# A change to a kernel

A Trainium2 kernel in raw Bass. Each change is traced through the code before it is run; then its result is given, and at the end why.

## The inputs

From the reference program:

~~~python
D_MODEL = 1024
BATCH = 1
SEQ = 1024
DEPTH = 1
ATTN_HEADS = 8
ATTN_KV_HEADS = 2
ATTN_HEAD_DIM = 64
WINDOW = 128
ATTN_BLOCK = 128
NUM_BUCKETS = 32
MAX_DISTANCE = 128
GLA_HEADS = 4
GLA_DK = 64
GLA_DV = 128
GLA_GATE_RANK = 16
GLA_GATE_NORM = 16.0
GLA_CHUNK = 64
D_FF = 4 * D_MODEL
EPS = 1e-6
N_MOD = 6
ATTN_Q = ATTN_HEADS * ATTN_HEAD_DIM
ATTN_KV = ATTN_KV_HEADS * ATTN_HEAD_DIM
GLA_K = GLA_HEADS * GLA_DK
GLA_V = GLA_HEADS * GLA_DV
SPLIT_SIZES = (ATTN_Q, ATTN_KV, ATTN_KV, GLA_K, GLA_K, GLA_V, GLA_V, GLA_GATE_RANK)
SPLIT_POINTS = tuple(int(s) for s in np.cumsum(SPLIT_SIZES)[:-1])
D_IN = int(sum(SPLIT_SIZES))
D_MIX = ATTN_Q + GLA_V
kernel_name = "hybrid_swa_gla_adaln_layer"
_drawn_inputs = setup_inputs
def setup_inputs(seed: int = 0) -> dict:
    key = jax.random.key(seed)
    ks = jax.random.split(key, 14)
    nrm = jax.random.normal
    f32 = jnp.float32
    return {
        "x": nrm(ks[0], (BATCH, SEQ, D_MODEL), f32),
        "c": nrm(ks[1], (BATCH, D_MODEL), f32),
        "w_ada": nrm(ks[2], (DEPTH, D_MODEL, N_MOD * D_MODEL), f32) * (0.5 * D_MODEL ** -0.5),
        "b_ada": nrm(ks[3], (DEPTH, N_MOD * D_MODEL), f32) * 0.01,
        "w_in": nrm(ks[4], (DEPTH, D_MODEL, D_IN), f32) * D_MODEL ** -0.5,
        "w_gate_up": nrm(ks[5], (DEPTH, GLA_GATE_RANK, GLA_K), f32) * GLA_GATE_RANK ** -0.5,
        "b_gate": nrm(ks[6], (DEPTH, GLA_K), f32) * 0.1,
        "gla_norm_g": 1.0 + 0.01 * nrm(ks[7], (DEPTH, GLA_DV), f32),
        "attn_sinks": nrm(ks[8], (DEPTH, ATTN_HEADS), f32) * 0.5,
        "rel_bias": nrm(ks[9], (NUM_BUCKETS, ATTN_HEADS), f32) * 0.5,
        "w_out": nrm(ks[10], (DEPTH, D_MIX, D_MODEL), f32) * D_MIX ** -0.5,
        "w_mlp_in": nrm(ks[11], (DEPTH, D_MODEL, D_FF), f32) * D_MODEL ** -0.5,
        "w_mlp_out": nrm(ks[12], (DEPTH, D_FF, D_MODEL), f32) * D_FF ** -0.5,
        "final_norm_g": 1.0 + 0.01 * nrm(ks[13], (D_MODEL,), f32),
    }
def setup_inputs(seed=0):
    import zlib
    import numpy as np
    out = dict(_drawn_inputs(seed))
    spreads = {}
    factors = {'b_ada': 3.586,
     'b_gate': 7.848,
     'gla_norm_g': 8.0,
     'attn_sinks': 8.0,
     'rel_bias': 3.143,
     'final_norm_g': 5.525}
    for name, (base, spread) in spreads.items():
        noise = np.random.default_rng([zlib.crc32(name.encode()), seed]).standard_normal(out[name].shape)
        drawn = base * np.exp(spread * noise) if base else spread * noise
        out[name] = __import__('jax').numpy.asarray(drawn.astype(out[name].dtype))
    for name, factor in factors.items():
        out[name] = (out[name] * factor).astype(out[name].dtype)
    return out
~~~

## The kernel

This version passes the check below. Parts that the changes do not touch are left out, as marked.

~~~python
import numpy as np
import concourse.bass as bass
from concourse import mybir
from concourse.alu_op_type import AluOpType as ALU
F32 = mybir.dt.float32
F32R = mybir.dt.float32r
I32 = mybir.dt.int32
ACT = mybir.ActivationFunctionType
AX = mybir.AxisListType
ds = bass.ds
P = 128
D = 1024
T = 1024
KT = D // P
NT = T // P
HALF = 512
HEADS = 8
DH = 64
BUCKETS = 32
MAX_DISTANCE = 128
GLA_HEADS = 4
DK = 64
DV = 128
CHUNK = 64
RANK = 16
GATE_NORM = 16.0
EPS = 1e-6
FF = 4096
GROUP = 512
NG = FF // GROUP
NCH = T // CHUNK
Q0, K0, V0, QG0, KG0, VG0, GO0, Z0 = 0, 512, 640, 768, 1024, 1280, 1792, 2304
SLOT = 2048
LOWEST = -3.0e38
KIB = 1024
DGE_SCRATCH = 2048
SLOT_F, SLOT_T, SLOT_O, SLOT_M = 0, 5, 9, 13
G_N1 = 0
G_F = G_N1 + 16
G_N1_HALVES = (G_N1, G_N1 + 10)
G_F_FIRST = (G_N1 + 8, G_N1 + 18)
G_Z = G_F + 20
G_V = G_Z + 2
G_G = G_V + 2
G_T = G_G + 4
G_O = G_T + 16
G_N2 = G_O + 32
G_M = G_N2 + 16
G_N2_HALVES = (G_N2, G_N2 + 10)
G_M_FIRST = (G_N2 + 8, G_N2 + 18)
SLOT_LAST = SLOT_M + 4 * NG - 1
def bucket_of(dist):
    max_exact = BUCKETS // 2
    d = np.maximum(dist, 0)
    large = max_exact + (np.log(np.maximum(d, max_exact) / max_exact)
                         / np.log(MAX_DISTANCE / max_exact) * (BUCKETS - max_exact)).astype(np.int32)
    return np.where(d < max_exact, d, np.minimum(large, BUCKETS - 1)).astype(np.int32)
def constants():
    onehot = np.zeros((BUCKETS + 1, 384), np.float32)
    dist = 255 - np.arange(384)
    valid = (dist >= 0) & (dist < P)
    onehot[np.where(valid, bucket_of(dist), BUCKETS), np.arange(384)] = 1.0
    j, i = np.arange(P)[:, None], np.arange(P)[None, :]
    tri = ((j <= i) & (j // CHUNK == i // CHUNK)).astype(np.float32)
    return {"identity": np.eye(P, dtype=np.float32), "reversal": np.eye(P, dtype=np.float32)[::-1].copy(), "bucket_onehot": onehot, "chunk_causal": tri}
class Chain:
    def __init__(self, eng, sem):
        self.eng, self.sem, self.count, self.turn, self.per_turn = eng, sem, 0, None, 0
    def link(self, instruction):
        instruction.then_inc(self.sem, 1)
        self.count += 1
        if self.turn is None:
            self.eng.wait_ge(self.sem, self.count)
        else:
            self.eng.wait_ge(self.sem, self.turn * self.per_turn + self.count)
    def enter(self, turn, per_turn):
        self.turn, self.per_turn, self.start = turn, per_turn, self.count
    def leave(self, turns):
        assert self.count - self.start == self.per_turn, (self.count, self.start, self.per_turn)
        self.count = self.start + turns * self.per_turn
        self.turn = None
def build(nc, x, c, w_ada, b_ada, w_in, w_gate_up, b_gate, gla_norm_g, attn_sinks, rel_bias,
# ... lines 83 to 90 left out
    bias_rows = nc.dram_tensor("bias_rows", [HEADS, 384], F32, kind="Internal")
    base = DGE_SCRATCH + 128
    def at(kib, name, shape, dt=F32):
        return nc.alloc_sbuf_tensor_at(name, [P, *shape], dt, offset=base + int(kib * KIB))
    act_hi = at(0, "act_hi", [KT, T], F32R)
    act_lo = at(32, "act_lo", [KT, T], F32R)
    ada_w_first = at(0, "ada_w_first", [2 * KT, D])
    x_in = at(64, "x_in", [NT, D])
    x_nrm = at(96, "x_nrm", [NT, D])
    q_t = at(64, "q_t", [4, T])
    k_t = at(80, "k_t", [P + T])
    v_tok = at(84.5, "v_tok", [NT + 1, P])
    gq_t = at(89, "gq_t", [2, T])
# ... lines 104 to 115 left out
    prob = at(134, "prob", [HEADS, 2 * P])
# ... lines 117 to 120 left out
    bias = at(146, "bias", [HEADS, 2 * P])
# ... lines 122 to 144 left out
    def vec(n):
        taken[0] += n
        return small[:, taken[0] - n:taken[0]]
    c_in, c_exp, cond = vec(KT), vec(KT), vec(KT)
    ada_col = vec(6 * KT)
# ... lines 150 to 159 left out
    bank = [nc.alloc_psum_tensor(f"bank{i}", [P, 512], F32) for i in range(8)]
    def sem(name):
        return nc.alloc_semaphore(name)
# ... lines 163 to 165 left out
    s_zeros = sem("mask_and_state_zeros")
# ... lines 167 to 175 left out
    s_gated, s_hi, s_lo = (sem(n) for n in ("raw_gated", "slot_hi", "slot_lo"))
    s_full, s_free = sem("psum_full"), sem("psum_free")
# ... lines 178 to 182 left out
    s_act = sem("act_stage")
# ... lines 184 to 186 left out
    s_sg_e, s_sg, s_sg_full = sem("silu_exp"), sem("silu_ready"), sem("g_out_full")
    s_sc_full, s_sc_free, s_nm, s_exp, s_pn = (
        sem(n) for n in ("scores_full", "scores_read", "neg_max", "exps", "probs_ready"))
    s_pt_full, s_pt_a, s_pt_v = sem("probs_t_full"), sem("probs_t_by_scalar"), sem("probs_t_by_vector")
# ... lines 191 to 200 left out
    s_vch, s_sch, s_pool = sem("vector_own"), sem("scalar_own"), sem("pool_own")
# ... lines 202 to 207 left out
    LAND = 64
    block = nc.Block()
    with block:
# ... lines 211 to 213 left out
            def ada_first(part):
                for j in range(KT // 2):
                    sp.dma_start(ada_w_first[:, part * KT + 2 * j:part * KT + 2 * j + 2, :],
                                 w_ada_d[:, 2 * j:2 * j + 2, part * D:(part + 1) * D])\
                        .then_inc(s_ada_first[part * KT // 2 + j], 16)
            def fill(s, par, sources):
                if not isinstance(s, int) or s >= 2:
                    sp.wait_ge(s_lo, s - 1)
                for dst, src in sources(par):
                    sp.dma_start(dst, src).then_inc(s_raw[par], 16)
            def raw_k(par):
                return raw[:, par, :].rearrange("p (k c) -> p k c", k=KT)
            def q_columns(s):
                return lambda par: [(raw_k(par)[:, :, m * P + g * DH:m * P + g * DH + DH],
                                     w_in_d[:, :, Q0 + g * 256 + (2 * s + m) * DH:Q0 + g * 256 + (2 * s + m) * DH + DH])
                                    for m in range(2) for g in range(2)]
            def columns(w, c0, width=256):
                return lambda par: [(raw_k(par)[:, 2 * j:2 * j + 2, :], w[:, 2 * j:2 * j + 2, ds(c0, width)])
                                    for j in range(4)]
# ... lines 233 to 248 left out
            def out_rows(c0):
                def parts(par):
                    r = raw_k(par)
                    yield r[0:DH, 0:4, :], w_out_d[0:256, c0:c0 + 256].rearrange("(t p) n -> p t n", p=DH)
                    yield r[DH:P, 0:4, :], w_out_d[256:512, c0:c0 + 256].rearrange("(t p) n -> p t n", p=DH)
                    for j in range(2):
                        yield (r[:, 4 + 2 * j:6 + 2 * j, :],
                               w_out_d[512 + 256 * j:768 + 256 * j, c0:c0 + 256].rearrange("(t p) n -> p t n", p=P))
                return parts
            def down_rows(g, half):
                def parts(par):
                    for j in range(4):
                        yield (raw[:, par, j * 512:(j + 1) * 512],
                               w_down_d[ds(g * GROUP + j * P, P), half * 512:half * 512 + 512])
                return parts
# ... lines 264 to 282 left out
            def pair(g):
                for half in range(2):
                    fill(SLOT_M + 2 + 4 * g + half, (SLOT_M + half) % 2,
                         columns(w_up_d, (g + 1) * GROUP + 256 * half))
                for half in range(2):
                    fill(SLOT_M + 4 + 4 * g + half, (SLOT_M + half) % 2, down_rows(g, half))
# ... lines 289 to 300 left out
        def _(pool):
            pool.memset(ones[:, :], 1.0).then_inc(s_set, 1)
            pool.wait_ge(s_set, 1)
            pool.memset(rel_ext[BUCKETS:BUCKETS + 1, :], LOWEST).then_inc(s_set, 1)
            for part in range(2, 6):
                if part in gate_rows:
                    if part == 5:
                        pool.wait_ge(s_ada_sum, 1)
                    pool.dma_start(ada_b[0:1, :], b_ada[0:1, part * D:(part + 1) * D]).then_inc(s_ada_b, 16)
                if part == 2:
                    pool.wait_ge(s_x[NT - 1], 16)
                for k in range(KT):
                    j = (part - 2) * KT + k
                    if j >= 4:
                        pool.wait_ge(s_ada_used, 2 * KT + j - 3)
                    pool.dma_start(ada_w[:, j % 4, :], w_ada_d[:, k, part * D:(part + 1) * D])\
                        .then_inc(s_ada_w[j % 4], 16)
                if part == 2:
                    pool.wait_ge(s_rows, 1)
                    pool.dma_start(bias_rows.ap(), rows_sb).then_inc(s_rows_out, 16)
            pool.wait_ge(s_ada_used, 6 * KT)
            pool.dma_start(w_gate[0:RANK, :], w_gate_up[0]).then_inc(s_wg, 16)
            with nc.allow_non_contiguous_dma(reason="128 gains, one a partition"):
                pool.dma_start(gain_col, gla_norm_g[0].rearrange("(p a) -> p a", a=1)).then_inc(s_gn, 16)
            pool.wait_ge(s_gate_v, 10)
            pool.memset(a_mask[:, :, :], 0.0).then_inc(s_zeros, 1)
            pool.memset(state_a[:, :, :], 0.0).then_inc(s_zeros, 1)
            for n in range(NT):
                pool.wait_ge(s_g_copy, n + 1)
                pool.tensor_scalar(g_low[:, :], g_copy[:, :], -1.0, 0.0, ALU.mult, ALU.max).then_inc(s_pool, 1)
                pool.wait_ge(s_pool, n + 1)
                pool.wait_ge(s_sg_e, n + 1)
                pool.tensor_tensor(silu_g[:, :], silu_g[:, :], g_low[:, :], ALU.add).then_inc(s_sg_sum, 1)
                pool.wait_ge(s_sigmoid, n + 1)
                pool.tensor_tensor(silu_g[:, :], g_copy[:, :], silu_g[:, :], ALU.mult).then_inc(s_sg, 1)
        @block.tensor
        def _(pe):
            def act(part):
                return act_lo if part else act_hi
            def wsl(part, par):
                return (w_lo if part else w_hi)[:, par, :]
            def stationary_half(par, half, g, turned=None):
                for m in range(2):
                    if not isinstance(g, int) or g + m >= 4:
                        pe.wait_ge(s_free, g + m - 3)
                    n = 0
                    for k in range(KT):
                        if turned is not None and m == 0:
                            pe.wait_ge(s_free, turned + k)
                        for a, b in ((0, 0), (0, 1), (1, 0)):
                            w = wsl(a, par)[:, k * 256 + m * P:k * 256 + m * P + P]
# ... lines 352 to 356 left out
            def stationary_weights(s, par, g):
                pe.wait_ge(s_lo, s + 1)
                for half in range(2):
                    stationary_half(par, half, g + 2 * half)
# ... lines 361 to 377 left out
            def tok_act(a, k, t):
                return act(a)[:, k, t * P:(t + 1) * P]
# ... lines 380 to 398 left out
            def turn_half(src, half, g, nrm):
                pe.wait_ge(s_nrm, nrm)
                for k in range(KT):
                    if g + k >= 4:
                        pe.wait_ge(s_free, g + k - 3)
                    for t in range(4):
                        mm = pe.transpose(bank[(g + k) % 4][:, t * P:(t + 1) * P],
                                          src[:, 4 * half + t, k * P:(k + 1) * P], ident[:, :])
                    mm.then_inc(s_full, 1)
            def turn_and_first_slot(src, norms, halves, first, s, par):
                for half in range(2):
                    turn_half(src, half, halves[half], norms + half + 1)
                    if half == 0:
                        pe.wait_ge(s_lo, s + 1)
                    stationary_half(par, half, first[half], halves[half] + 1)
# ... lines 414 to 461 left out
            def tok(n):
                return slice(n * P, (n + 1) * P)
# ... lines 464 to 476 left out
            def attend(n):
                for g in range(2):
                    pe.wait_ge(s_pt_a, 2 * n + g + 1)
                    pe.wait_ge(s_pt_v, 2 * n + g + 1)
                for g in range(2):
                    for kb in range(2):
                        mm = pe.matmul(bank[2][g * DH:(g + 1) * DH, :], v_tok[:, n + kb, g * DH:(g + 1) * DH],
                                       prob_t[:, g, kb, :], start=(kb == 0), stop=(kb == 1))
                mm.then_inc(s_oa_full, 1)
            def out_turned(n):
                pe.wait_ge(s_og, n + 1)
                for h in range(GLA_HEADS):
                    mm = pe.transpose(bank[4][:, h * P:(h + 1) * P], gla_out[:, h, :], ident[:, :])
                mm.then_inc(s_gt_full, 1)
# ... lines 491 to 515 left out
                for tt in range(2):
                    mm = pe.transpose(bank[6][:, tt * P:(tt + 1) * P], gks_t[:, tt, tok(n)], ident[:, :])
                mm.then_inc(s_ks_full, 1)
            def out_cols(h, rows):
                return bank[(6, 4)[h % 2]][rows, h // 2 * P:(h // 2 + 1) * P]
            def g_out(n, part):
                if part == 0:
                    if n == 0:
                        pe.wait_ge(s_lo, SLOT_T + 4)
                    else:
                        pe.wait_ge(s_pt_v, 2 * n)
                i = 0
                for k in range(KT):
                    for a, b in ((0, 0), (0, 1), (1, 0)):
                        mm = pe.matmul(bank[3][:, part * 256:part * 256 + 256], tok_act(a, k, n),
                                       wsl(b, (SLOT_T + part) % 2)[:, k * 256:(k + 1) * 256],
                                       start=(i == 0), stop=(i == 3 * KT - 1))
                        i += 1
                mm.then_inc(s_sg_full, 1)
            def gla_out_of(n):
                pe.wait_ge(s_at, n + 1)
# ... lines 537 to 551 left out
                for ch, state in enumerate((state_a, state_b)):
                    if ch == 1:
                        pe.wait_ge(s_st_b, n + 1)
                    elif n > 0:
                        pe.wait_ge(s_st_a, n)
                    else:
                        pe.wait_ge(s_zeros, 2)
                    for h in range(GLA_HEADS):
                        r = slice((h % 2) * DK, (h % 2) * DK + DK)
                        mm = pe.matmul(out_cols(h, slice(ch * CHUNK, (ch + 1) * CHUNK)),
                                       gq_t[r, h // 2, n * P + ch * CHUNK:n * P + (ch + 1) * CHUNK], state[r, h // 2, :],
                                       start=False, stop=True, skip_group_check=True)
                mm.then_inc(s_go_full, 1)
            pe.wait_ge(s_free, G_O)
            pe.wait_ge(s_gate_v, 10)
            front(0, 0, first=True)
# ... lines 568 to 595 left out
            def hidden(buf):
                return lambda a, k, t: (hid_lo if a else hid_hi)[:, buf, k, t * P:(t + 1) * P]
            def up(g, s, base_group):
                for half in range(2):
                    stationary_weights(s + half, (SLOT_M + half) % 2, base_group + 4 * half)
            def down(g_buf, s, base_group):
                for half in range(2):
                    moving_weights(s + half, (SLOT_M + half) % 2, base_group + 8 * half, range(NT),
                                   hidden(g_buf), GROUP // P, 512)
            def pair(g, buf):
                up(g + 1, SLOT_M + 2 + 4 * g, G_M + 8 + 24 * g)
                down(buf, SLOT_M + 4 + 4 * g, G_M + 16 + 24 * g)
# ... lines 608 to 614 left out
        def _(v):
            own = Chain(v, s_vch)
            def gate_slot(s, par, row, kt, width):
                o = raw[:, par, :].rearrange("p (k c) -> p k c", k=kt)
                v.tensor_tensor(o, o, row.unsqueeze(1).broadcast_to([P, kt, width]), ALU.mult).then_inc(s_gated, 1)
            def gate_out_slot(s, par, row):
                o = raw[:, par, :].rearrange("p (k c) -> p k c", k=KT)
                rows = row.unsqueeze(1).broadcast_to([P, KT // 2, 256])
                v.tensor_tensor(o[:, 0:KT // 2], o[:, 0:KT // 2], rows, ALU.mult)
                v.scalar_tensor_tensor(o[:, KT // 2:KT], o[:, KT // 2:KT], gain_col, rows, ALU.mult, ALU.mult)\
                    .then_inc(s_gated, 1)
            def split_lo(s, par):
                v.wait_ge(s_hi, s + 1)
                v.tensor_tensor(w_lo[:, par, :], raw[:, par, :], w_hi[:, par, :], ALU.subtract).then_inc(s_lo, 1)
            def landed(par, count):
                v.wait_ge(s_raw[par], count)
            def full(g):
                v.wait_ge(s_full, g + 1)
            def newton(y, vv, t):
                own.link(v.tensor_tensor(t, y, y, ALU.mult))
                own.link(v.tensor_tensor(t, t, vv, ALU.mult))
                own.link(v.tensor_scalar(t, t, -0.5, 1.5, ALU.mult, ALU.add))
                own.link(v.tensor_tensor(y, y, t, ALU.mult))
            def ada_part(part):
# ... lines 639 to 658 left out
                if part in gate_rows:
                    v.wait_ge(s_ada_used, (part + 1) * KT)
                    v.wait_ge(s_ada_b, 16 if part == 2 else 32)
                    v.tensor_tensor(acc[0:1, :], acc[0:1, :], ada_b[0:1, :], ALU.add).then_inc(s_ada_sum, 1)
            def ada_column(part, nth):
                v.wait_ge(s_ada_full, nth)
                v.scalar_tensor_tensor(ada_col[:, part * KT:(part + 1) * KT], bank[4][:, part * KT:(part + 1) * KT],
                                       1.0 if part in (1, 4) else 0.0, b_col[:, part * KT:(part + 1) * KT],
                                       ALU.add, ALU.add).then_inc(s_ada_col, 1)
            def norm_var(half, norms):
                cols = slice(4 * half, 4 * half + 4)
                v.wait_ge(s_sq, norms + half + 1)
                v.tensor_scalar(var[:, cols], ssq[:, cols], 1.0 / D, EPS, ALU.mult, ALU.add).then_inc(s_var, 1)
            def norm_scale(src, dst, half, norms):
                cols = slice(4 * half, 4 * half + 4)
                v.wait_ge(s_root, norms + half + 1)
                newton(rstd[:, cols], var[:, cols], newt[:, cols])
                for t in range(4 * half, 4 * half + 4):
                    ins = v.tensor_scalar(dst[:, t, :], src[:, t, :], rstd[:, t:t + 1], None, ALU.mult)
                ins.then_inc(s_nrm, 1)
            def norm_lo(half, k, g, stages):
                v.wait_ge(s_act, stages + k + 1)
                v.tensor_tensor(act_lo[:, k, half * HALF:(half + 1) * HALF], bank[(g + k) % 4][:, :],
                                act_hi[:, k, half * HALF:(half + 1) * HALF], ALU.subtract).then_inc(s_free, 1)
            v.wait_ge(s_c_exp, 1)
            own.link(v.tensor_scalar(c_exp, c_exp, 1.0, None, ALU.add))
            own.link(v.reciprocal(c_exp, c_exp))
            own.link(v.tensor_tensor(cond, c_in, c_exp, ALU.mult))
            ada_part(0)
            split_lo(0, 0)
# ... lines 689 to 698 left out
            def features(s, half, g):
                for m in range(2):
                    full(g + m)
                    if s == 3:
                        dst = (k_t[:, P + half * HALF:P + (half + 1) * HALF] if m == 0 else
                               gks_t[:, 0, half * HALF:(half + 1) * HALF])
                    else:
                        buf, tile = dests[s][m]
                        dst = buf[:, tile, half * HALF:(half + 1) * HALF]
                    v.tensor_copy(dst, bank[2 * half + m][:, :]).then_inc(s_free, 1)
            for k in range(KT):
                norm_lo(0, k, G_N1_HALVES[0], 0)
                if k == 2:
                    norm_var(1, 0)
            norm_scale(x_in, x_nrm, 1, 0)
            split_lo(1, 1)
            v.wait_ge(s_rows_full, 1)
            v.tensor_copy(rows_sb, bank[7][0:HEADS, 0:384]).then_inc(s_rows, 1)
            v.wait_ge(s_nrm, 2)
            features(0, 0, G_F_FIRST[0])
            for k in range(KT):
                norm_lo(1, k, G_N1_HALVES[1], KT)
            features(0, 1, G_F_FIRST[1])
            split_lo(2, 0)
            v.memset(v_tok[:, 0, :], 0.0)
            ada_part(2)
            for s in range(1, 5):
                if s == 1:
                    v.wait_ge(s_zhi, 1)
                    v.tensor_tensor(z_lo[:, :, :], z_raw[:, :, :], z_hi[:, :, :], ALU.subtract).then_inc(s_zlo, 1)
                for half in range(2):
                    features(s, half, G_F + 4 * s + 2 * half)
# ... lines 731 to 735 left out
            for half in range(2):
                full(G_Z + half)
                v.tensor_copy(z_t[0:RANK, half * HALF:(half + 1) * HALF], bank[half][0:RANK, :]).then_inc(s_free, 1)
            for half in range(2):
                full(G_V + half)
                v.tensor_copy(v_tok[:, 1 + 4 * half:5 + 4 * half, :], bank[2 + half][:, :].rearrange("p (t d) -> p t d", t=4))\
                    .then_inc(s_free, 1)
            v.wait_ge(s_sink, 32)
            for tt in range(2):
# ... lines 745 to 752 left out
            def gates():
# ... lines 754 to 770 left out
                for tt in range(2):
# ... lines 772 to 776 left out
                    v.tensor_tensor(c3, cum_last3[:, tt, :].unsqueeze(2).broadcast_to([P, NCH, CHUNK]), c3,
                                    ALU.subtract).then_inc(s_gate_v, 1)
                    yield
                    v.wait_ge(s_gate_s, 2 + 3 * tt + 3)
                    v.tensor_tensor(gks_t[:, tt, :], gk_t[:, tt, :], tmp_a[:, :], ALU.mult).then_inc(s_gate_v, 1)
                    v.tensor_tensor(gk_t[:, tt, :], gk_t[:, tt, :], tmp_b[:, :], ALU.mult).then_inc(s_gate_v, 1)
            gate_steps = gates()
            next(gate_steps)
            for s in range(2):
                for t in range(NT):
                    full(G_T + 8 * s + t)
                    src = bank[t % 4][:, 0:256]
                    v.tensor_copy(gv_tok[:, t, 256 * s:256 * s + 256], src).then_inc(s_free, 1)
                    next(gate_steps, None)
                split_lo(s + SLOT_T + 2, (s + SLOT_T) % 2)
            for _ in gate_steps:
                pass
            v.wait_ge(s_free, G_O)
            v.wait_ge(s_bias_read, 1)
            v.wait_ge(s_zeros, 2)
            v.wait_ge(s_lo, SLOT_O)
            def turned(n, g):
                v.wait_ge(s_pt_full, 4 * n + 2 * g + 2)
                v.tensor_copy(prob_t[:, g, 1, :], bank[3][:, :]).then_inc(s_pt_v, 1)
            def scores(n, g, first=False):
                for j in range(2):
                    hp = 2 * g + j
                    v.wait_ge(s_sc_full, 4 * n + hp + 1)
                    if not first and j == 0:
                        v.wait_ge(s_pt_full, 4 * (n - 1) + 2 * g + 2)
                    lo = P if first else 0
                    v.scalar_tensor_tensor(prob[:, 2 * hp:2 * hp + 2, lo:256],
                                           bank[hp % 2][:, :].rearrange("p (h k) -> p h k", h=2)[:, :, lo:256],
                                           DH ** -0.5, bias[:, 2 * hp:2 * hp + 2, lo:256], ALU.mult, ALU.add)\
                        .then_inc(s_sc_free, 1)
                h = slice(4 * g, 4 * g + 4)
                v.wait_ge(s_sc_free, 4 * n + 2 * g + 2)
                own.link(v.tensor_reduce(mx[:, h], prob[:, h, :], AX.X, ALU.max))
                own.link(v.scalar_tensor_tensor(nm[:, h], mx[:, h], -1.0, n_sink[:, h], ALU.mult, ALU.min))
                v.tensor_tensor(sd[:, h], nm[:, h], n_sink[:, h], ALU.subtract).then_inc(s_nm, 1)
            def normalise(n, g):
                h = slice(4 * g, 4 * g + 4)
                v.wait_ge(s_exp, 2 * n + g + 1)
                own.link(v.tensor_tensor(den[:, h], rs[:, h], es[:, h], ALU.add))
                own.link(v.reciprocal(den[:, h], den[:, h]))
                for i in range(4 * g, 4 * g + 4):
                    ins = v.tensor_scalar(prob[:, i, :], prob[:, i, :], den[:, i:i + 1], None, ALU.mult)
                ins.then_inc(s_pn, 1)
            def mix(lo4, hi4, b, wait, count, done):
                v.wait_ge(wait, count)
                v.tensor_tensor(lo4, b[:, :].rearrange("p (t q) -> p t q", t=4), hi4, ALU.subtract).then_inc(done, 1)
            def gla_mask(n):
                for hh in range(2):
                    ins = v.copy_predicated(a_mask[:, hh:GLA_HEADS:2, :],
                                            tri[:, :].bitcast(I32).unsqueeze(1).broadcast_to([P, 2, P]),
                                            bank[(5, 7)[hh]][:, 0:2 * P].rearrange("p (h q) -> p h q", h=2))
                ins.then_inc(s_at, 1)
            def gla_state_b(n):
                v.wait_ge(s_ds_full, n + 1)
                for tt in range(2):
                    ins = v.scalar_tensor_tensor(state_b[:, tt, :], state_a[:, tt, :], dec(n, 0, tt),
                                                 bank[5][:, tt * P:(tt + 1) * P], ALU.mult, ALU.add)
                ins.then_inc(s_st_b, 1)
            def dec(n, ch, tt):
                return decay[:, ds(tt * NCH + 2 * n + ch, 1)]
            def gla_next_state(n):
                v.wait_ge(s_gsq, n + 1)
                v.tensor_scalar(gvar, gss, 1.0 / DV, EPS, ALU.mult, ALU.add).then_inc(s_gvar, 1)
                v.wait_ge(s_st_b, n + 1)
                for tt in range(2):
                    ins = v.scalar_tensor_tensor(state_a[:, tt, :], state_b[:, tt, :], dec(n, 1, tt),
                                                 bank[7][:, tt * P:(tt + 1) * P], ALU.mult, ALU.add)
                ins.then_inc(s_st_a, 1)
            def gla_finish(n):
                v.wait_ge(s_sg, n + 1)
                v.wait_ge(s_grt, n + 1)
                newton(grs, gvar, gnt)
                for h in range(GLA_HEADS):
                    ins = v.scalar_tensor_tensor(gla_out[:, h, :], bank[(6, 4)[h % 2]][:, h // 2 * P:(h // 2 + 1) * P],
                                                 grs[:, h:h + 1], silu_g[:, h * DV:(h + 1) * DV], ALU.mult, ALU.mult)
                ins.then_inc(s_og, 1)
            def mix_attn(n):
                mix(act_lo[:, 0:4, ds(n * P, P)], act_hi[:, 0:4, ds(n * P, P)], bank[2], s_oa_hi, n + 1, s_oa_lo)
            def mix_gla(n):
                mix(act_lo[:, 4:8, ds(n * P, P)], act_hi[:, 4:8, ds(n * P, P)], bank[4], s_gt_hi, n + 1, s_gt_lo)
            own.link(v.memset(prob[:, :, 0:P], LOWEST))
            scores(0, 0, first=True)
            scores(0, 1, first=True)
            v.wait_ge(s_at_full, 1)
            gla_mask(0)
            normalise(0, 0)
            gla_state_b(0)
            normalise(0, 1)
            landed(SLOT_O % 2, LAND * (SLOT_O // 2 + 1))
            v.wait_ge(s_gate_copied, 1)
            v.wait_ge(s_gn, 16)
            gate_out_slot(SLOT_O, SLOT_O % 2, gate1[:, 0:256])
            LINKS = 12
# ... lines 875 to 887 left out
                normalise(n, 1)
                gla_state_b(n)
                own.leave(NT - 1)
            turned(NT - 1, 0)
            turned(NT - 1, 1)
            gla_next_state(NT - 1)
            gla_finish(NT - 1)
            mix_attn(NT - 1)
            mix_gla(NT - 1)
            split_lo(SLOT_O, SLOT_O % 2)
            def gated_out_slot(i):
                so = SLOT_O + i
                landed(so % 2, LAND * (so // 2 + 1))
                gate_out_slot(so, so % 2, gate1[:, 256 * i:256 * (i + 1)])
                split_lo(so, so % 2)
            for s in range(4):
                for t in range(NT):
                    full(G_O + 8 * s + t)
                    if s == 0 and t % 4 == 0:
                        v.wait_ge(s_x1[t // 4], 64)
                    d = x1[:, t, 256 * s:256 * s + 256]
                    v.tensor_tensor(d, bank[t % 4][:, 0:256], d, ALU.add).then_inc(s_free, 1)
                    if s == 0 and t == 3:
                        gated_out_slot(1)
                    if s == 3 and t == 5:
                        norm_var(0, 2)
                    if s == 3 and t == 6:
                        norm_scale(x1, x1_nrm, 0, 2)
                if s < 2:
                    gated_out_slot(s + 2)
                elif s == 2:
                    split_lo(SLOT_M, SLOT_M % 2)
            def up_lo(g, buf, stage, tiles=range(8)):
                for i in tiles:
                    slot, half, m = i // 4, (i // 2) % 2, i % 2
                    v.wait_ge(s_act, stage + i + 1)
                    cols = slice(half * HALF, (half + 1) * HALF)
                    v.tensor_tensor(hid_lo[:, buf, 2 * slot + m, cols], bank[i % 4][:, :],
                                    hid_hi[:, buf, 2 * slot + m, cols], ALU.subtract).then_inc(s_free, 1)
                    if i == 3:
                        yield 0
                yield 1
            for k in range(KT):
                norm_lo(0, k, G_N2_HALVES[0], 16)
                if k == 2:
                    norm_var(1, 2)
            norm_scale(x1, x1_nrm, 1, 2)
            split_lo(SLOT_M + 1, (SLOT_M + 1) % 2)
            next(up_lo(0, 0, 24, range(0, 2)))
            for k in range(KT):
                norm_lo(1, k, G_N2_HALVES[1], 26)
            next(up_lo(0, 0, 32, range(2, 4)))
            def split_gated(s, par, half):
                landed(par, LAND * (s // 2 + 1) if isinstance(s, int) else s * (LAND // 2) + (LAND if par == 0 else LAND // 2))
                gate_slot(s, par, gate2[:, half * 512:half * 512 + 512], GROUP // P, 512)
            p0, p1 = SLOT_M % 2, (SLOT_M + 1) % 2
            def down_add(g, half, last=False):
                for t in range(NT):
                    full(g + t)
                    d = x1[:, t, half * 512:(half + 1) * 512]
                    v.tensor_tensor(d, bank[t % 4][:, :], d, ALU.add).then_inc(s_free, 1)
                    if t == 3:
                        yield 0
                yield 1
# ... lines 952 to 985 left out
            def final_var(t):
                v.wait_ge(s_sq, 4 + t + 1)
                v.tensor_scalar(var[:, t:t + 1], ssq[:, t:t + 1], 1.0 / D, EPS, ALU.mult, ALU.add).then_inc(s_var, 1)
            def final_scale(t):
                v.wait_ge(s_root, 4 + t + 1)
                newton(rstd[:, t:t + 1], var[:, t:t + 1], newt[:, t:t + 1])
                v.scalar_tensor_tensor(x1[:, t, :], x1[:, t, :], rstd[:, t:t + 1], gate1[:, :], ALU.mult, ALU.mult)\
                    .then_inc(s_fin, 1)
# ... lines 994 to 1003 left out
        def _(a):
            a.preload_act_table_set("natural_log_exp_and_others")
            own = Chain(a, s_sch)
            def split_hi(s, par, used, gated=None):
                if gated is not None:
                    a.wait_ge(s_gated, gated)
                else:
                    count = (LAND * (s // 2 + 1) if isinstance(s, int)
                             else s * (LAND // 2) + (LAND if par == 0 else LAND // 2))
                    a.wait_ge(s_raw[par], count)
                if used is not None:
                    a.wait_ge(s_full, used)
                a.activation(w_hi[:, par, :], raw[:, par, :], ACT.Copy).then_inc(s_hi, 1)
            def root(y, vv, t):
                own.link(a.activation(t, vv, ACT.Ln))
                return a.activation(y, t, ACT.Exp, scale=-0.5)
            def squares(src, dst, half, ready):
                for t in range(4 * half, 4 * half + 4):
                    a.wait_ge(*ready(t))
                    ins = a.activation(dst[:, t, :], src[:, t, :], ACT.Square, accum_out=ssq[:, t:t + 1])
                ins.then_inc(s_sq, 1)
            def norm_root(half, norms):
                a.wait_ge(s_var, norms + half + 1)
                root(rstd[:, 4 * half:4 * half + 4], var[:, 4 * half:4 * half + 4], lnv[:, 4 * half:4 * half + 4])\
                    .then_inc(s_root, 1)
            def norm_hi(half, k, g, shift, scale):
                b = bank[(g + k) % 4][:, :]
                a.wait_ge(s_full, g + k + 1)
                own.link(a.activation(b, b, ACT.Identity, bias=ada_col[:, shift * KT + k:shift * KT + k + 1],
                                      scale=ada_col[:, scale * KT + k:scale * KT + k + 1]))
                a.activation(act_hi[:, k, half * HALF:(half + 1) * HALF], b, ACT.Copy).then_inc(s_act, 1)
            a.wait_ge(s_c, 16)
            a.activation(c_exp, c_in, ACT.Exp, scale=-1.0).then_inc(s_c_exp, 1)
            split_hi(0, 0, None)
            squares(x_in, x_nrm, 0, lambda t: (s_x[t], 16))
            norm_root(0, 0)
            squares(x_in, x_nrm, 1, lambda t: (s_x[t], 16))
# ... lines 1041 to 1048 left out
            a.wait_ge(s_z_raw, 16)
            a.activation(z_hi[:, :, :], z_raw[:, :, :], ACT.Copy).then_inc(s_zhi, 1)
            def gate_copy(row, nth):
                a.wait_ge(s_gate_full, nth)
                for h in range(2):
                    ins = a.activation(row[:, h * 512:(h + 1) * 512], bank[5 + h][:, :], ACT.Copy)
                ins.then_inc(s_gate_copied, 1)
# ... lines 1056 to 1061 left out
            for tt in range(2):
                a.wait_ge(s_gate_v, 2 * tt + 1)
                own.link(a.activation(tmp_a[:, :], tmp_a[:, :], ACT.Exp))
                a.activation(tmp_a[:, :], tmp_a[:, :], ACT.Ln, bias=ones[:, 0:1]).then_inc(s_gate_s, 1)
            a.wait_ge(s_gate_v, 4)
            own.link(a.activation(decay3, cum[:, :, CHUNK - 1:T:CHUNK], ACT.Exp, scale=1.0 / GATE_NORM))
            for tt in range(2):
                if tt == 1:
                    a.wait_ge(s_gate_v, 7)
                a.activation(tmp_a[:, :], cum[:, tt, :], ACT.Exp, scale=1.0 / GATE_NORM).then_inc(s_gate_s, 1)
                a.activation(tmp_b[:, :], cum[:, tt, :], ACT.Exp, scale=-1.0 / GATE_NORM).then_inc(s_gate_s, 1)
                if tt == 0:
                    split_hi(SLOT_T + 2, SLOT_T % 2, G_T + 8)
                a.wait_ge(s_gate_v, 5 + 3 * tt)
                a.activation(tmp_a[:, :], cum[:, tt, :], ACT.Exp, scale=1.0 / GATE_NORM).then_inc(s_gate_s, 1)
            a.wait_ge(s_gate_v, 10)
            for i in range(4):
                ins = a.activation(bias[:, 2 * i:2 * i + 2, :], bank[4 + i][:, :].rearrange("p (h k) -> p h k", h=2),
                                   ACT.Copy)
            ins.then_inc(s_bias_read, 1)
            split_hi(SLOT_T + 3, (SLOT_T + 1) % 2, G_T + 16)
            def turned(n, g):
                a.wait_ge(s_pt_full, 4 * n + 2 * g + 1)
                a.activation(prob_t[:, g, 0, :], bank[2][:, :], ACT.Copy).then_inc(s_pt_a, 1)
            def exps(n, g):
                a.wait_ge(s_nm, 2 * n + g + 1)
                for h in range(4 * g, 4 * g + 4):
                    a.activation(prob[:, h, :], prob[:, h, :], ACT.Exp, bias=nm[:, h:h + 1], accum_out=rs[:, h:h + 1])
                a.activation(es[:, 4 * g:4 * g + 4], sd[:, 4 * g:4 * g + 4], ACT.Exp).then_inc(s_exp, 1)
            def keys(n):
                a.wait_ge(s_ks_full, n + 1)
                a.activation(gks_tok[:, :], bank[6][:, 0:2 * P], ACT.Copy).then_inc(s_ks, 1)
            def mix_hi(tiles, n, b, wait, done):
                a.wait_ge(wait, n + 1)
                a.activation(act_hi[:, tiles, ds(n * P, P)], b[:, :].rearrange("p (t q) -> p t q", t=4), ACT.Copy)\
                    .then_inc(done, 1)
            def gla_squares(n):
                a.wait_ge(s_go_full, n + 1)
                for h in range(GLA_HEADS):
                    ins = a.activation(gla_out[:, h, :], bank[(6, 4)[h % 2]][:, h // 2 * P:(h // 2 + 1) * P], ACT.Square, accum_out=gss[:, h:h + 1])
                ins.then_inc(s_gsq, 1)
            def silu_exp(n):
                a.wait_ge(s_sg_full, 2 * n + 2)
                if not isinstance(n, int):
                    a.wait_ge(s_og, n)
                a.activation(g_copy[:, :], bank[3][:, :], ACT.Copy).then_inc(s_g_copy, 1)
                own.link(a.activation(silu_g[:, :], bank[3][:, :], ACT.Abs))
                own.link(a.activation(silu_g[:, :], silu_g[:, :], ACT.Exp, scale=-1.0))
                a.activation(silu_g[:, :], silu_g[:, :], ACT.Ln, bias=ones[:, 0:1]).then_inc(s_sg_e, 1)
            def sigmoid(n):
                a.wait_ge(s_sg_sum, n + 1)
                a.activation(silu_g[:, :], silu_g[:, :], ACT.Exp, scale=-1.0).then_inc(s_sigmoid, 1)
            def gla_root(n):
                a.wait_ge(s_gvar, n + 1)
                root(grs, gvar, gln).then_inc(s_grt, 1)
# ... lines 1117 to 1128 left out
                mix_hi(slice(0, 4), n - 1, bank[2], s_oa_full, s_oa_hi)
                exps(n, 1)
                mix_hi(slice(4, 8), n - 1, bank[4], s_gt_full, s_gt_hi)
                keys(n)
                silu_exp(n)
                own.leave(NT - 1)
            turned(NT - 1, 0)
            turned(NT - 1, 1)
            gla_squares(NT - 1)
            sigmoid(NT - 1)
            gla_root(NT - 1)
            mix_hi(slice(0, 4), NT - 1, bank[2], s_oa_full, s_oa_hi)
            mix_hi(slice(4, 8), NT - 1, bank[4], s_gt_full, s_gt_hi)
            a.wait_ge(s_sg_full, 2 * NT)
            split_hi(SLOT_O, SLOT_O % 2, None, gated=1)
            split_hi(SLOT_O + 1, (SLOT_O + 1) % 2, None, gated=2)
            split_hi(SLOT_O + 2, SLOT_O % 2, G_O + 8, gated=3)
            split_hi(SLOT_O + 3, (SLOT_O + 1) % 2, G_O + 16, gated=4)
            split_hi(SLOT_M, SLOT_M % 2, G_O + 24)
            def whole(t):
                return s_free, G_O + 24 + t + 1
            squares(x1, x1_nrm, 0, whole)
# ... lines 1151 to 1153 left out
            def up_hi(base_group, buf, tiles):
                for i in tiles:
                    slot, half, m = i // 4, (i // 2) % 2, i % 2
                    b = bank[i % 4][:, :]
                    a.wait_ge(s_full, base_group + i + 1)
                    own.link(a.activation(b, b, ACT.Relu))
                    own.link(a.activation(b, b, ACT.Square))
                    a.activation(hid_hi[:, buf, 2 * slot + m, half * HALF:(half + 1) * HALF], b, ACT.Copy)\
                        .then_inc(s_act, 1)
            def group_turn(g, buf, last):
                s = SLOT_M + 2 + 4 * g
                base_group = G_M + 8 + 24 * g
                gated = 4 + 2 * g
                up_hi(base_group, buf, range(0, 4))
                split_hi(s + 2, p0, base_group + 4, gated=gated + 1)
                up_hi(base_group, buf, range(4, 8))
                split_hi(s + 3, p1, base_group + 8, gated=gated + 2)
                split_hi(s + 4, p0, base_group + 16, gated=gated + 3 if last else None)
                split_hi(s + 5, p1, base_group + 24, gated=gated + 4 if last else None)
# ... lines 1173 to 1198 left out
_INS = ["x", "c", "w_ada", "b_ada", "w_in", "w_gate_up", "b_gate", "gla_norm_g", "attn_sinks", "rel_bias",
        "w_out", "w_mlp_in", "w_mlp_out", "final_norm_g"]
def kernel(**inputs):
# ... lines 1202 to 1207 left out
    for name, a in given.items():
        arrays[f"in_{name}"] = a
        args.append(nc.dram_tensor(f"in_{name}", a.shape, F32, kind="ExternalInput").ap())
    args.append(nc.dram_tensor("out", (1, T, D), F32, kind="ExternalOutput").ap())
# ... lines 1212 to 1215 left out
~~~

## The check

Each version is built for the chip and then run in the instruction-level simulator with its race detector on. The run must end, and the outputs must be finite and agree with the reference within bounds. A version can fail by a data race, a semaphore race, a deadlock, NaN or inf, wrong values, a read of memory that it has not written, or a refusal by the build. The simulator fills memory that was never written with NaN and refuses most reads of bytes that still belong to an earlier tile.

## Change 1, to the kernel above

~~~diff
--- before.py
+++ after.py
@@ -94,6 +94,7 @@
         return nc.alloc_sbuf_tensor_at(name, [P, *shape], dt, offset=base + int(kib * KIB))
     act_hi = at(0, "act_hi", [KT, T], F32R)
     act_lo = at(32, "act_lo", [KT, T], F32R)
+    act_full = at(32, "act_full", [KT, T])
     ada_w_first = at(0, "ada_w_first", [2 * KT, D])
     x_in = at(64, "x_in", [NT, D])
     x_nrm = at(96, "x_nrm", [NT, D])
@@ -325,6 +326,7 @@
             pool.wait_ge(s_gate_v, 10)
             pool.memset(a_mask[:, :, :], 0.0).then_inc(s_zeros, 1)
             pool.memset(state_a[:, :, :], 0.0).then_inc(s_zeros, 1)
+            pool.memset(prob[:, :, 0:P], LOWEST).then_inc(s_zeros, 1)
             for n in range(NT):
                 pool.wait_ge(s_g_copy, n + 1)
                 pool.tensor_scalar(g_low[:, :], g_copy[:, :], -1.0, 0.0, ALU.mult, ALU.max).then_inc(s_pool, 1)
@@ -519,11 +521,10 @@
             def out_cols(h, rows):
                 return bank[(6, 4)[h % 2]][rows, h // 2 * P:(h // 2 + 1) * P]
             def g_out(n, part):
-                if part == 0:
-                    if n == 0:
-                        pe.wait_ge(s_lo, SLOT_T + 4)
-                    else:
-                        pe.wait_ge(s_pt_v, 2 * n)
+                if n == 0:
+                    pe.wait_ge(s_lo, SLOT_T + 3 + part)
+                elif part == 0:
+                    pe.wait_ge(s_pt_v, 2 * n)
                 i = 0
                 for k in range(KT):
                     for a, b in ((0, 0), (0, 1), (1, 0)):
@@ -555,7 +556,7 @@
                     elif n > 0:
                         pe.wait_ge(s_st_a, n)
                     else:
-                        pe.wait_ge(s_zeros, 2)
+                        pe.wait_ge(s_zeros, 3)
                     for h in range(GLA_HEADS):
                         r = slice((h % 2) * DK, (h % 2) * DK + DK)
                         mm = pe.matmul(out_cols(h, slice(ch * CHUNK, (ch + 1) * CHUNK)),
@@ -676,10 +677,15 @@
                 for t in range(4 * half, 4 * half + 4):
                     ins = v.tensor_scalar(dst[:, t, :], src[:, t, :], rstd[:, t:t + 1], None, ALU.mult)
                 ins.then_inc(s_nrm, 1)
-            def norm_lo(half, k, g, stages):
+            def norm_lo(half, k, g, stages, shift, scale):
+                cols = slice(half * HALF, (half + 1) * HALF)
+                whole = bank[(g + k) % 4][:, :]
                 v.wait_ge(s_act, stages + k + 1)
-                v.tensor_tensor(act_lo[:, k, half * HALF:(half + 1) * HALF], bank[(g + k) % 4][:, :],
-                                act_hi[:, k, half * HALF:(half + 1) * HALF], ALU.subtract).then_inc(s_free, 1)
+                if k % 2 == 1:
+                    whole = act_full[:, k, cols]
+                    own.link(v.tensor_scalar(whole, bank[(g + k) % 4][:, :], ada_col[:, scale * KT + k:scale * KT + k + 1],
+                                             ada_col[:, shift * KT + k:shift * KT + k + 1], ALU.mult, ALU.add))
+                v.tensor_tensor(act_lo[:, k, cols], whole, act_hi[:, k, cols], ALU.subtract).then_inc(s_free, 1)
             v.wait_ge(s_c_exp, 1)
             own.link(v.tensor_scalar(c_exp, c_exp, 1.0, None, ALU.add))
             own.link(v.reciprocal(c_exp, c_exp))
@@ -707,7 +713,7 @@
                         dst = buf[:, tile, half * HALF:(half + 1) * HALF]
                     v.tensor_copy(dst, bank[2 * half + m][:, :]).then_inc(s_free, 1)
             for k in range(KT):
-                norm_lo(0, k, G_N1_HALVES[0], 0)
+                norm_lo(0, k, G_N1_HALVES[0], 0, 0, 1)
                 if k == 2:
                     norm_var(1, 0)
             norm_scale(x_in, x_nrm, 1, 0)
@@ -717,7 +723,7 @@
             v.wait_ge(s_nrm, 2)
             features(0, 0, G_F_FIRST[0])
             for k in range(KT):
-                norm_lo(1, k, G_N1_HALVES[1], KT)
+                norm_lo(1, k, G_N1_HALVES[1], KT, 0, 1)
             features(0, 1, G_F_FIRST[1])
             split_lo(2, 0)
             v.memset(v_tok[:, 0, :], 0.0)
@@ -788,13 +794,13 @@
                     src = bank[t % 4][:, 0:256]
                     v.tensor_copy(gv_tok[:, t, 256 * s:256 * s + 256], src).then_inc(s_free, 1)
                     next(gate_steps, None)
-                split_lo(s + SLOT_T + 2, (s + SLOT_T) % 2)
+                if s == 0:
+                    split_lo(SLOT_T + 2, SLOT_T % 2)
             for _ in gate_steps:
                 pass
             v.wait_ge(s_free, G_O)
             v.wait_ge(s_bias_read, 1)
-            v.wait_ge(s_zeros, 2)
-            v.wait_ge(s_lo, SLOT_O)
+            v.wait_ge(s_zeros, 3)
             def turned(n, g):
                 v.wait_ge(s_pt_full, 4 * n + 2 * g + 2)
                 v.tensor_copy(prob_t[:, g, 1, :], bank[3][:, :]).then_inc(s_pt_v, 1)
@@ -859,9 +865,9 @@
                 mix(act_lo[:, 0:4, ds(n * P, P)], act_hi[:, 0:4, ds(n * P, P)], bank[2], s_oa_hi, n + 1, s_oa_lo)
             def mix_gla(n):
                 mix(act_lo[:, 4:8, ds(n * P, P)], act_hi[:, 4:8, ds(n * P, P)], bank[4], s_gt_hi, n + 1, s_gt_lo)
-            own.link(v.memset(prob[:, :, 0:P], LOWEST))
             scores(0, 0, first=True)
             scores(0, 1, first=True)
+            split_lo(SLOT_T + 3, (SLOT_T + 1) % 2)
             v.wait_ge(s_at_full, 1)
             gla_mask(0)
             normalise(0, 0)
@@ -891,10 +897,10 @@
             turned(NT - 1, 0)
             turned(NT - 1, 1)
             gla_next_state(NT - 1)
+            split_lo(SLOT_O, SLOT_O % 2)
             gla_finish(NT - 1)
             mix_attn(NT - 1)
             mix_gla(NT - 1)
-            split_lo(SLOT_O, SLOT_O % 2)
             def gated_out_slot(i):
                 so = SLOT_O + i
                 landed(so % 2, LAND * (so // 2 + 1))
@@ -909,9 +915,9 @@
                     v.tensor_tensor(d, bank[t % 4][:, 0:256], d, ALU.add).then_inc(s_free, 1)
                     if s == 0 and t == 3:
                         gated_out_slot(1)
+                    if s == 3 and t == 4:
+                        norm_var(0, 2)
                     if s == 3 and t == 5:
-                        norm_var(0, 2)
-                    if s == 3 and t == 6:
                         norm_scale(x1, x1_nrm, 0, 2)
                 if s < 2:
                     gated_out_slot(s + 2)
@@ -928,14 +934,14 @@
                         yield 0
                 yield 1
             for k in range(KT):
-                norm_lo(0, k, G_N2_HALVES[0], 16)
+                norm_lo(0, k, G_N2_HALVES[0], 16, 3, 4)
                 if k == 2:
                     norm_var(1, 2)
             norm_scale(x1, x1_nrm, 1, 2)
             split_lo(SLOT_M + 1, (SLOT_M + 1) % 2)
             next(up_lo(0, 0, 24, range(0, 2)))
             for k in range(KT):
-                norm_lo(1, k, G_N2_HALVES[1], 26)
+                norm_lo(1, k, G_N2_HALVES[1], 26, 3, 4)
             next(up_lo(0, 0, 32, range(2, 4)))
             def split_gated(s, par, half):
                 landed(par, LAND * (s // 2 + 1) if isinstance(s, int) else s * (LAND // 2) + (LAND if par == 0 else LAND // 2))
@@ -1029,9 +1035,14 @@
             def norm_hi(half, k, g, shift, scale):
                 b = bank[(g + k) % 4][:, :]
                 a.wait_ge(s_full, g + k + 1)
-                own.link(a.activation(b, b, ACT.Identity, bias=ada_col[:, shift * KT + k:shift * KT + k + 1],
-                                      scale=ada_col[:, scale * KT + k:scale * KT + k + 1]))
-                a.activation(act_hi[:, k, half * HALF:(half + 1) * HALF], b, ACT.Copy).then_inc(s_act, 1)
+                hi = act_hi[:, k, half * HALF:(half + 1) * HALF]
+                affine = dict(bias=ada_col[:, shift * KT + k:shift * KT + k + 1],
+                              scale=ada_col[:, scale * KT + k:scale * KT + k + 1])
+                if k % 2 == 0:
+                    own.link(a.activation(b, b, ACT.Identity, **affine))
+                    a.activation(hi, b, ACT.Copy).then_inc(s_act, 1)
+                else:
+                    a.activation(hi, b, ACT.Identity, **affine).then_inc(s_act, 1)
             a.wait_ge(s_c, 16)
             a.activation(c_exp, c_in, ACT.Exp, scale=-1.0).then_inc(s_c_exp, 1)
             split_hi(0, 0, None)
@@ -1075,11 +1086,11 @@
                 a.wait_ge(s_gate_v, 5 + 3 * tt)
                 a.activation(tmp_a[:, :], cum[:, tt, :], ACT.Exp, scale=1.0 / GATE_NORM).then_inc(s_gate_s, 1)
             a.wait_ge(s_gate_v, 10)
+            split_hi(SLOT_T + 3, (SLOT_T + 1) % 2, G_T + 16)
             for i in range(4):
                 ins = a.activation(bias[:, 2 * i:2 * i + 2, :], bank[4 + i][:, :].rearrange("p (h k) -> p h k", h=2),
                                    ACT.Copy)
             ins.then_inc(s_bias_read, 1)
-            split_hi(SLOT_T + 3, (SLOT_T + 1) % 2, G_T + 16)
             def turned(n, g):
                 a.wait_ge(s_pt_full, 4 * n + 2 * g + 1)
                 a.activation(prob_t[:, g, 0, :], bank[2][:, :], ACT.Copy).then_inc(s_pt_a, 1)
@@ -1132,6 +1143,8 @@
                 keys(n)
                 silu_exp(n)
                 own.leave(NT - 1)
+            a.wait_ge(s_sg_full, 2 * NT)
+            split_hi(SLOT_O, SLOT_O % 2, None, gated=1)
             turned(NT - 1, 0)
             turned(NT - 1, 1)
             gla_squares(NT - 1)
@@ -1139,8 +1152,6 @@
             gla_root(NT - 1)
             mix_hi(slice(0, 4), NT - 1, bank[2], s_oa_full, s_oa_hi)
             mix_hi(slice(4, 8), NT - 1, bank[4], s_gt_full, s_gt_hi)
-            a.wait_ge(s_sg_full, 2 * NT)
-            split_hi(SLOT_O, SLOT_O % 2, None, gated=1)
             split_hi(SLOT_O + 1, (SLOT_O + 1) % 2, None, gated=2)
             split_hi(SLOT_O + 2, SLOT_O % 2, G_O + 8, gated=3)
             split_hi(SLOT_O + 3, (SLOT_O + 1) % 2, G_O + 16, gated=4)
~~~

### Trace

1. Hunks, in order.
 - `act_full`: F32 [KT, T] at 32 KiB, the same bytes as `act_lo`.
 - Pool: a third memset, `prob[:, :, 0:P]`, raising `s_zeros` to 3.
 - PE `g_out`: for n = 0 each part waits `s_lo` at `SLOT_T + 3 + part`.
 - PE state read for n = 0: `s_zeros` 3 instead of 2.
 - `norm_lo`: for odd k, VectorE computes the affine into `act_full`, links, then subtracts.
 - Calls of `norm_lo`: new shift and scale parts, (0, 1) and (3, 4).
 - Vector: `split_lo(8)` leaves the token loop and goes after `scores(0, 1)`; the wait on `s_lo` at SLOT_O and the own memset are removed; `s_zeros` is awaited at 3.
 - Vector: `split_lo(SLOT_O)` moves before `gla_finish(7)`; `norm_var`/`norm_scale` move one tile earlier.
 - ACT: `norm_hi` for odd k writes `act_hi` straight from PSUM; `split_hi(8)` moves before the bias copies; `split_hi(9)` moves before `turned(7, 0)`.

2. `act_full`, bytes. KT*T*4 = 32 KiB from 32 to 64 KiB, exactly `act_lo`'s bytes. For k = 1, half 0, VectorE writes `act_full[:, 1, 0:512]`, `own.link` increments `s_vch` and waits, and the subtract then reads that slice and writes the same elements under `act_lo`. Could the second instruction read stale bytes? The VectorE page says the DRAIN after every op does not make a same-engine read-after-write safe and that a semaphore does; `self.eng.wait_ge(self.sem, self.count)` supplies it. The subtract is elementwise with exact overlap. PE reads the bytes only after `s_free`, which the subtract increments. Older users of these bytes stand before the same `v.wait_ge(s_act, ...)` as when the subtract was the first writer.

3. Odd k, the PSUM side. ACT reads the bank, writes `act_hi`, and increments `s_act`; VectorE waits for `stages + k + 1` and then reads the bank. The two engines' reads of one bank are thus ordered. PE may refill only after `s_free`, which comes after the linked VectorE read. Even k is as before. One `s_act` and one `s_free` per k remain, so the group numbers hold.

4. Odd k, operands. `tensor_scalar` takes one PSUM tensor and two F32 [P, 1] scalars, multiply then add: x*scale + shift. `ada_column` adds 1.0 for parts 1 and 4, which matches scale = 1 and 4. Is `ada_col` visible to VectorE, which wrote it? ACT uses the same columns in `norm_hi` before the `s_act` that VectorE awaits; ACT's own wait for `s_ada_col` is in lines left out. ACT's fused rounding and VectorE's two roundings may differ in a last bit, but the low part is `whole - act_hi`, so hi + lo restores VectorE's value. No value fault.

5. Chain counts. The new links lie outside the `enter`/`leave` region, and the removed memset link did too. `enter` takes `self.start` from the running count, so LINKS = 12 is unaffected. The ACT links removed for odd k are also outside its loop.

6. Pool memset of `prob`. It covers 8*128 elements per partition within 134 to 142 KiB. VectorE waits for `s_zeros` 3 before `scores`, so the reduce over all 256 columns sees LOWEST. `scores(0, g, first=True)` writes only columns 128 to 255. Was the old memset held by more? It stood after `s_free` at G_O, `s_bias_read`, `s_zeros` and `s_lo`; the new one has only `s_gate_v` 10. Earlier tenants of 134 to 142 KiB would matter. Those allocations are left out, so no conflict can be shown. At `s_gate_v` 10 the printed gate work has issued its last reads of `tmp_a` and `tmp_b`. Pool writes SBUF, not PSUM, which is legal.

7. `g_out(0, part)`. Split of slot s leaves `s_lo` at s + 1. Part 0 uses parity 5 % 2 = 1, slot 7, needing 8 = SLOT_T + 3. Part 1 uses parity 0, slot 8, needing 9. Both thresholds are right. For later n the old `s_pt_v` wait remains for part 0.

8. Slot 8 movement. ACT's `split_hi(8)` waits for `s_raw[0]` = 64*(4+1) = 320 and for `s_full` = G_T + 16. The fill waits for `s_lo` 7, already given by slot 6; the groups need token copies and gate steps whose ACT inputs were issued earlier. No cycle. VectorE writes `w_lo` parity 0 after `s_hi` 9, itself after PE finished slot 6. SP fills slot 9 after `s_lo` 8, from `split_lo(7)`, still in the loop; slot 10 waits for 9 and so cannot overwrite `raw` parity 0 early.

9. Could `scores(0, 1)` and `g_out(0, 1)` wait on each other? VectorE gives `s_lo` 9 only after scores 2 and 3 of tile 0. A cycle would need PE to queue `g_out(0, 1)` before those scores. The PE sequence after `front(0, 0, first=True)` and the body of `front` are left out; the printed lines do not show that order.

10. Slot 9, weights. ACT's `split_hi(9)` waits for `s_sg_full` 16, after both parts of `g_out(7)`, so nothing reads `w_hi` or `w_lo` parity 1 any longer. `s_gated` 1 comes from the `gate_out_slot` before the loop. VectorE's `split_lo(9)` waits for `s_hi` 10, issued before ACT's `turned(7, 0)`. No cycle.

11. Slot 9, activations. Before, `s_lo` 10 came after `mix_attn(7)` and `mix_gla(7)` in VectorE order; now it precedes both. Does PE then read `act_lo` tile 7, or overwrite bank 2 at group t = 2, before `mix_attn(7)` has read it? `s_free` does not cover that: the bound for that group was met before the loop. PE's `out_turned(7)` waits only for `s_og` 8. The mixes do raise their own semaphores, `s_oa_lo` and `s_gt_lo`, to 8. Whether PE awaits them before the out projection lies in the lines left out and in `moving_weights`. If it relied on `s_lo` alone, this would be a race; the printed lines do not decide it.

12. Final norm. At s = 3, t = 4 VectorE waits for `s_sq` 3; ACT's squares need `s_free` up to G_O + 28, given by t = 3. `norm_scale` at t = 5 awaits `s_root` 3 from that variance. No wait needs a later VectorE instruction.

13. Bias copies after `split_hi(8)`. VectorE still waits for `s_bias_read` 1; the copies only start later. `w_hi` parity 0 is free by `s_full` G_T + 16.

14. Weighing. The riskiest new access is the in-place `act_full`/`act_lo` pair, closed by `own.link`. Two places rest on unprinted lines: the earlier `s_lo` 10 against the last mixes, where dedicated semaphores exist, and the earlier tenant of `prob`. No printed line shows a failure. The forecast is a pass, with a data race as the main alternative.

Verdict before the run: it passes the check (chance of passing: 68 in 100).

### Result

The version passed the check.

## Why change 1 passed

A near version failed with a data race:

~~~text
PsumBankConflict: PSUM bank conflict (core 0): DVE READ(bank1) and the earlier Activation READ(bank1) both use PSUM bank 1, partitions 0-31, and nothing orders them: the earlier instruction is Activation instruction #15 and engine DVE is only synchronized with Activation instructions through #14.
Prior Instruction I-6363 : ACT Activation wait:S[psum_full]>=2 out=[dt.float32r@act_hi_49_set+1024:[[8192, 128], [1, 512]]] in=[dt.float32@bank1_set:[[512, 128], [1, 512]], dt.float32@small_97_set+25:[[400, 128], [1, 1]], dt.float32@small_97_set+33:[[400, 128], [1, 1]], 0] func=ActivationFunctionType.Identity  update:S[act_stage]++1
[cut]
~~~

From that version to this one (the hunks that bear on the fault; 6 others are left out):

~~~diff
--- before.py
+++ after.py
@@ -681,10 +681,9 @@
                 cols = slice(half * HALF, (half + 1) * HALF)
                 whole = bank[(g + k) % 4][:, :]
+                v.wait_ge(s_act, stages + k + 1)
                 if k % 2 == 1:
-                    full(g + k)
                     whole = act_full[:, k, cols]
                     own.link(v.tensor_scalar(whole, bank[(g + k) % 4][:, :], ada_col[:, scale * KT + k:scale * KT + k + 1],
                                              ada_col[:, shift * KT + k:shift * KT + k + 1], ALU.mult, ALU.add))
-                v.wait_ge(s_act, stages + k + 1)
                 v.tensor_tensor(act_lo[:, k, cols], whole, act_hi[:, k, cols], ALU.subtract).then_inc(s_free, 1)
             v.wait_ge(s_c_exp, 1)
~~~

The easiest place to break was the odd-k path of `norm_lo`. VectorE now reads `bank[(g + k) % 4]` itself, while ACT's `norm_hi` reads the same bank to write `act_hi`. The line that keeps it right is `v.wait_ge(s_act, stages + k + 1)`, standing before the `tensor_scalar`. ACT's odd-k activation increments `s_act`, so its bank read is complete first. VectorE's last step, `.then_inc(s_free, 1)`, then frees the bank.

The near version waited there only with `full(g + k)`, which PE raises and which lets both engines start together. It waited for `s_act` only before the subtract. Its message fits k = 1, half 0: bank (0+1) % 4 = 1, `psum_full>=2` (g + k + 1), `act_hi` offset 1*1024, and `ada_col` offsets 24+1 = 25 and 24+9 = 33. It names a DVE read against an ACT read of bank1 with nothing ordering them.

The deciding rule is in the message and also on the PSUM page of the Trainium skill: two engines must not access one bank and quadrant at once, reads against reads included. In the kernel before change 1 the same `s_act` wait stood before VectorE's only bank read.

The in-place `act_full`/`act_lo` pair is ordered by `own.link`.

On a chip. No chip run of this version is shown, and a pass in the simulator leaves that open.

The trace in hindsight. The forecast was right. Step 3 decided it, by naming the `s_act` wait before VectorE's bank read; step 14 ranked the `own.link` pair as riskier, though the near run failed on the bank.

Step 6 is false in "the new one has only `s_gate_v` 10": Pool's own queue had also waited for `s_x[NT - 1]` 16, `s_rows` 1, `s_ada_sum` 1 and `s_ada_used` up to 48 before that memset. Step 12 is false in its label "Final norm": `norm_var(0, 2)` and `norm_scale(x1, x1_nrm, 0, 2)` belong to the second norm, before the MLP, while the final norm is in `final_var` and `final_scale`; its semaphore counts hold. Step 14 counts two places that rest on unprinted lines, but step 9 is a third.

Steps 6, 9 and 11 left doubts on left-out lines: the earlier tenant of `prob`, the PE order in `front`, and whether PE awaits the last mixes. The pass shows that none fails the check; it does not show which unprinted line closes each one.

To carry over. When a second engine starts reading a PSUM bank and quadrant that another engine also reads after the same full semaphore, check that one engine's read is ordered after the other's, as by a wait for the other engine's completion semaphore before its own first bank read, because that full semaphore alone lets the two reads collide.
